# A change to a kernel

A Trainium2 kernel in raw Bass. Each change is traced through the code before it is run; then its result is given, and at the end why.

## The inputs

From the reference program:

~~~python
D_MODEL = 1024
BATCH = 1
SEQ = 1024
DEPTH = 2
DEC_BATCH = 8
DEC_SEQ = 8
PAST_LEN = 8192
PAGE_SIZE = 128
GLA_HEADS = 4
GLA_DK = 32
GLA_DV = 64
GLA_WIDTH = GLA_HEADS * GLA_DV
GLA_LOWRANK = 16
GLA_GATE_TAU = 16.0
GLA_CHUNK = 32
LRU_WIDTH = 256
LRU_BLOCKS = 4
LRU_BLOCK_W = LRU_WIDTH // LRU_BLOCKS
CONV_WIDTH = 4
LRU_C = 8.0
MLA_HEADS = 8
MLA_NOPE = 64
MLA_ROPE = 32
MLA_V = 64
MLA_WIDTH = MLA_HEADS * MLA_V
MLA_Q_LORA = 256
MLA_KV_LORA = 128
ROPE_THETA = 10000.0
ATTN_Q_BLOCK = 128
MIX_WIDTH = GLA_WIDTH + LRU_WIDTH + MLA_WIDTH
D_FF = -(-8 * D_MODEL // (3 * 256)) * 256
DEEPNORM_ALPHA = (2.0 * DEPTH) ** 0.25
DEEPNORM_BETA = (8.0 * DEPTH) ** -0.25
IN_SIZES = (GLA_HEADS * GLA_DK, GLA_HEADS * GLA_DK, GLA_WIDTH, GLA_WIDTH, GLA_LOWRANK,
            LRU_WIDTH, LRU_WIDTH, MLA_Q_LORA, MLA_KV_LORA, MLA_ROPE)
IN_COLS = sum(IN_SIZES)
kernel_name = 'hybrid_gla_rglru_mla_deepnorm_adaln_step'
~~~

The reference program's inputs, by name, type and shape:

~~~text
x_prompt: float32 [1, 1024, 1024]
x_sample: float32 [8, 8, 1024]
c_prompt: float32 [1, 1024]
c_sample: float32 [8, 1024]
state_gla: float32 [2, 8, 4, 32, 64]
state_lru: float32 [2, 8, 256]
state_conv: float32 [2, 8, 3, 256]
cache_ckv: float32 [2, 640, 128, 128]
cache_krope: float32 [2, 640, 128, 32]
page_table: int32 [8, 64]
ln_in_g: float32 [1024]
ln_in_b: float32 [1024]
w_ada: float32 [2, 1024, 6144]
b_ada: float32 [2, 6144]
w_in: float32 [2, 1024, 1712]
gla_w_gate: float32 [2, 16, 128]
gla_b_gate: float32 [2, 128]
gla_norm_g: float32 [2, 64]
lru_conv_w: float32 [2, 4, 256]
lru_conv_b: float32 [2, 256]
lru_w_a: float32 [2, 4, 64, 64]
lru_b_a: float32 [2, 256]
lru_w_x: float32 [2, 4, 64, 64]
lru_b_x: float32 [2, 256]
lru_lambda: float32 [2, 256]
mla_q_norm_g: float32 [2, 256]
mla_w_uq: float32 [2, 256, 8, 96]
mla_kv_norm_g: float32 [2, 128]
mla_w_uk: float32 [2, 128, 8, 64]
mla_w_uv: float32 [2, 128, 8, 64]
w_out: float32 [2, 1024, 1024]
ln1_g: float32 [2, 1024]
ln1_b: float32 [2, 1024]
ffn_w_gu: float32 [2, 1024, 5632]
ffn_w_down: float32 [2, 2816, 1024]
ln2_g: float32 [2, 1024]
ln2_b: float32 [2, 1024]
~~~

## The kernel

This version passes the check below. Parts that the changes do not touch are left out, as marked.

~~~python
from contextlib import ExitStack
import numpy as np
import concourse.bass as bass
from concourse import mybir
F32 = mybir.dt.float32
BF16 = mybir.dt.bfloat16
F32R = mybir.dt.float32r
I32 = mybir.dt.int32
ALU = mybir.AluOpType
ACT = mybir.ActivationFunctionType
AX = mybir.AxisListType
P = 128
D = 1024
KD = D // P
DEPTH = 2
assert DEPTH == 2
TP = 1024
SB, ST = 8, 8
TS = SB * ST
T = TP + TS
NBLK = 9
SMP = NBLK - 1
GROUPS = [(0, 384), (384, 384), (768, 320)]
PAST, PAGE = 8192, 128
H_GLA, DK, DV = 4, 32, 64
LOWRANK = 16
TAU = 16.0
GC = 32
LRU_C = 8.0
# ... lines 30 to 42 left out
CA = 512
# ... lines 44 to 46 left out
Q_CW, Q_CB, Q_BA, Q_BX, Q_LAM, Q_N = 80, 88, 90, 92, 94, 96
# ... lines 48 to 50 left out
def up(n):
    return -(-n // 32) * 32
# ... lines 53 to 92 left out
def build(nc, a, out, n_phys):
    ctx = ExitStack()
    with ctx:
        base0 = -(-nc.sbuf_base // 64) * 64
        def at(name, off, shape, dt=F32):
            return nc.alloc_sbuf_tensor_at(name, shape, dt, offset=base0 + off)[:]
        o_xt, o_ht, o_c = 0, KD * T * 4, 2 * KD * T * 4
        XT = at("xT", o_xt, [P, KD, T])
        HT = at("hT", o_ht, [P, KD, T])
# ... lines 102 to 108 left out
        PRM = at("params", o, [P, Q_N]); o += up(Q_N * 4)
        EPS = at("eps", o, [P, 2]); o += up(32)
# ... lines 111 to 116 left out
        RS = at("ln_rstd", o, [P, 2, 1]); o += up(32)
        TMPF = at("ffn_sample_tmp", o, [P, 2, TS]); o += up(2 * TS * 4)
        KRT = at("kr_sampleT", o, [ROPE, TS]); o += up(TS * 4)
        o_small = o
        o += 3072 + 1536 + 1152 + 160 + 512
        r1 = -(-o // 64) * 64
# ... lines 123 to 128 stand in the diff
        TOKA = at("gv_gg", o, [P, NBLK, CA]); o += up(NBLK * CA * 4)
        o_tokb = o
        TOKB = at("glr_dq_dkv_kr", o, [P, NBLK, CB]); o += up(NBLK * CB * 4)
        r2 = -(-o // 64) * 64
        end = nc.sbuf_usable_end - base0
# ... lines 134 to 136 left out
        def bank(i, n=1):
            return PSUM[:, i:i + n, :].rearrange("p b x -> p (b x)")
# ... lines 139 to 142 left out
        def sem(name):
            s = held[-1].enter_context(nc.semaphore(name))
            taken.append(s.num)
            return s
# ... lines 147 to 156 left out
        def run(stage, *args):
            with ExitStack() as own:
                held.append(own)
                before = len(taken)
                stage(*args)
                clear(taken[before:])
                held.pop()
        def chain(eng, name):
            s, n = sem(name), [0]
            def link(ins):
                n[0] += 1
                ins.then_inc(s, 1)
                eng.wait_ge(s, n[0])
            return link
        def bc(ap, n):
            return ap.unsqueeze(len(ap.shape)).to_broadcast(list(ap.shape) + [n])
        def ln_rows(pe, dve, act, src, tr, st, sq, rs, nm, lk):
# ... lines 174 to 182 left out
            if act is not None:
                def norm(blk):
# ... lines 185 to 187 left out
                    act.activation(Z[0:n, blk, :], v[0:n, :], ACT.Identity, bias=SD[0:n, blk % 2, 1:2],
                                   scale=RS[0:n, blk % 2, :]).then_inc(nm, 1)
# ... lines 190 to 312 left out
        def of(name, at=None):
            v = a[name] if name in a else out[name]
            names = "abcdefg"[:len(v.shape) - 1]
            return v[bass.ds(layer[0] if at is None else at, 1)].rearrange(f"o {' '.join(names)} -> (o {names[0]}) {' '.join(names[1:])}")
# ... lines 317 to 335 left out
                def _(sp):
                    load(sp, 0)
                    sp.dma_start(PRM[:, Q_ADA:Q_ADA + 48], a["params"][DEPTH - 1, :, Q_ADA:Q_ADA + 48]).then_inc(s_p, 16)
                @block.scalar
                def _(act):
                    load(act, 1)
                    for j in range(NA1):
                        act.wait_ge(s_acc, j + 1)
                        act.copy(AV1[:, j], bank(j)).then_inc(s_row, 1)
# ... lines 345 to 359 left out
                def _(dve):
                    dve.memset(bank(0, NA1), 0.0).then_inc(s_z, 1)
                    dve.wait_ge(s_p, 16)
                    dve.wait_ge(s_done, 1)
                    ada_vectors(dve, s_add, bank(4), 4 * NA1)
        WAN = at("w_ada_pair", o_ht + 4 * T * 4, [P, 2, 2, KD, P])
        AEV = at("ada_rows", (end - 1024) // 32 * 32, [P, 256])
        ADA_PAIRS, ADA_BLK = 24, 3
# ... lines 368 to 380 left out
        def ada_pair(pe, pairs, q, s_aw, s_ac, s_aa):
            if q:
                pe.wait_ge(s_ac, q)
                ada_turn(pe, pairs[q - 1])
            pe.wait_ge(s_aw[q % 2], 16 * (q // 2 + 1))
            for k in range(KD):
                ins = ada_quarter(pe, bank(6)[:, 0:256].rearrange("p (m n) -> p m n", m=2), WAN[:, q % 2, :, k, :], k)
            ins.then_inc(s_aa, 1)
        def ada_keep(act, q, s_aa, s_ac):
            act.wait_ge(s_aa, q + 1)
            act.copy(AEV, bank(6)[:, 0:256]).then_inc(s_ac, 1)
# ... lines 392 to 409 left out
        def stage_in():
# ... lines 411 to 420 left out
            with nc.Block() as block:
# ... lines 422 to 468 left out
                def read(eng, par, g):
# ... lines 470 to 477 left out
                    ps = bank(g % 8)
# ... lines 479 to 518 left out
                def _(dve):
                    def split(i):
                        dve.wait_ge(s_th, i + 1)
                        dve.tensor_tensor(WTL[i % 3].bitcast(F32R), WTR[i % 3], WTH[i % 3],
                                          ALU.subtract).then_inc(s_tl, 1)
                    for k in range(KD):
                        dve.wait_ge(s_hh, k + 1)
                        dve.tensor_tensor(HIL[:, k].bitcast(F32R), HT[:, k], HIN[:, k], ALU.subtract).then_inc(s_hl, 1)
# ... lines 527 to 538 left out
                            read(dve, 1, g)
                @block.gpsimd
# ... lines 541 to 552 stand in the diff
        H0 = at("lru_h0", o, [P, 2, SB]); o += up(2 * SB * 4)
# ... lines 554 to 688 stand in the diff
        SBD = at("gla_state_blocks", o, [P, 8, 256]); o += up(8 * 1024)
# ... lines 690 to 704 stand in the diff
            s_oc, s_k2, s_n, s_sq, s_sw, s_og, s_t, s_tc, s_td = (sem(x) for x in (
                "gla_o_copied", "sample_factors", "gla_rms_sum", "gla_rms_root", "gate_silu", "gla_gated", "gla_turned",
                "gla_turn_read_act", "gla_turn_read_dve"))
            s_aw = [sem("w_ada_pair_0_in"), sem("w_ada_pair_1_in")]
            s_aa, s_ac, s_at, s_av = sem("ada_rows_in_psum"), sem("ada_rows_kept"), sem("ada_turned"), sem("ada_ready")
            s_az = sem("ada_bank_zero")
            pairs = range(ADA_PAIRS)
            HALVES = [(0, 5), (5, NBLK)]
            turns = [(c, b0, b1) for b0, b1 in ((0, 4), (4, 5), (5, NBLK)) for c in range(2)]
            GCHUNKS = [(0, 4), (4, 8), (8, NBLK)]
            def chunks(blk):
                return P // GC if blk < SMP else SB
            def gate_rows(g):
                b0, b1 = GCHUNKS[g]
                return (P, (b1 - b0) * P) if g < 2 else (TS, P)
# ... lines 720 to 735 stand in the diff
                    pool.memset(TOKA[TS:P, SMP, :], 0.0).then_inc(s_z, 1)
                    pool.memset(OG[TS:P, SMP, :], 0.0).then_inc(s_z, 1)
                    pool.wait_ge(s_g1, 1)
                    pool.wait_ge(s_z, 2)
# ... lines 740 to 745 stand in the diff
                        for b in range(b0, b1):
                            n = rows(b)
                            ins = pe.transpose(bank(g)[0:LOWRANK, (b - b0) * P:(b - b0) * P + n], TOKB[0:n, b, 0:LOWRANK],
                                               CST[0:n, C_ID:C_ID + n])
# ... lines 750 to 759 stand in the diff
                                            start=True, stop=True)
                        ins.then_inc(s_gp, 1)
                    def cumulate(blk):
                        n, nch = rows(blk), chunks(blk)
                        cg, cl = (C_GP, C_LP) if blk < SMP else (C_GS, C_LS)
                        if blk:
                            pe.wait_ge(s_f, blk)
# ... lines 767 to 770 left out
                    def attend(blk):
                        n = rows(blk)
                        pe.wait_ge(s_f, blk + 1)
# ... lines 774 to 800 left out
                    def output(blk):
# ... lines 802 to 805 left out
                        for h in range(H_GLA):
                            pe.matmul(bank(3)[0:n, DV * h:DV * h + DV], AM[0:n, blk % 2, h, 0:n],
                                      TOKA[0:n, blk, DV * h:DV * h + DV], start=(h == 0), stop=True,
                                      skip_group_check=True)
                        pe.wait_ge(s_bd, blk + 1)
# ... lines 811 to 817 stand in the diff
                                                stop=True, skip_group_check=True)
                        ins.then_inc(s_o, 1)
                    def turn(g):
                        c, b0, b1 = turns[g]
                        for b in range(b0, b1):
                            n = rows(b)
# ... lines 824 to 843 stand in the diff
                        pe.wait_ge(s_og, 1 if g < 4 else 2)
# ... lines 845 to 847 left out
                def turned(eng, copy, par, done):
                    for g in range(par, len(turns), 2):
                        c, b0, b1 = turns[g]
                        w = min(b1 * P, T) - b0 * P
                        eng.wait_ge(s_t, g + 1)
# ... lines 853 to 875 stand in the diff
                        if blk == 0:
                            act.wait_ge(s_z, 4)
                        if blk == SMP:
                            act.wait_ge(s_si, 32)
                            act.wait_ge(s_o, SMP)
                        elif blk >= 2:
                            act.wait_ge(s_o, blk - 1)
# ... lines 883 to 890 left out
                    def exps(blk):
                        n, nch = rows(blk), chunks(blk)
                        x = EX[:, blk % 2]
                        if blk >= 2:
                            act.wait_ge(s_f, blk - 1)
                            act.wait_ge(s_s, blk - 1)
                        act.wait_ge(s_cum, blk + 1)
                        act.activation(x[:, 2, 0:n], bank(0)[:, n:2 * n], ACT.Exp)
                        act.activation(EG[:, blk % 2, 0:nch], bank(0)[:, 2 * n:2 * n + nch], ACT.Exp)
                        act.activation(x[0:n, 3, :], bank(1)[0:n, 0:P], ACT.Exp).then_inc(s_e, 1)
# ... lines 901 to 916 stand in the diff
                        act.activation(v, v, ACT.Sqrt, scale=1.0 / DV, bias=EPS[:, 1:2]).then_inc(s_sq, 1)
                    turned(act, act.copy, 1, s_tc)
                @block.vector
# ... lines 920 to 940 stand in the diff
                        x = EX[:, blk % 2]
                        dve.wait_ge(s_cum, blk + 1)
# ... lines 943 to 955 stand in the diff
                    def second(blk):
                        n, t0 = rows(blk), blk * P
                        x = EX[:, blk % 2]
                        dve.wait_ge(s_e, 2 * blk + 2)
# ... lines 960 to 963 left out
                        ins.then_inc(s_f, 1)
# ... lines 965 to 972 left out
                    def states(blk):
                        dve.wait_ge(s_u, blk + 1)
                        if blk == SMP:
                            dve.wait_ge(s_bd, NBLK)
                            lk(dve.tensor_tensor(SSC, SSC, bc(EG[:, blk % 2, 0:SB], DV), ALU.mult))
                            dve.tensor_tensor(SSC, SSC, bank(4).rearrange("p (b v) -> p b v", b=SB),
                                              ALU.add).then_inc(s_s, 1)
# ... lines 980 to 991 left out
                    def keep(blk):
                        n = rows(blk)
                        dve.wait_ge(s_o, blk + 1)
                        dve.tensor_copy(OG[0:n, blk, :], bank(3)[0:n, 0:256]).then_inc(s_oc, 1)
                    def squares(i):
                        b0, b1 = HALVES[i]
                        dve.wait_ge(s_oc, b1)
                        x = GX[:, 0:b1 - b0, :]
                        lk(dve.tensor_tensor(x, OG[:, b0:b1], OG[:, b0:b1], ALU.mult))
                        dve.tensor_reduce(GS[:, H_GLA * b0:H_GLA * b1], x.rearrange("p b (h v) -> p (b h) v", h=H_GLA),
                                          AX.X, ALU.add).then_inc(s_n, 1)
                    def gated(i):
                        b0, b1 = HALVES[i]
                        v = GS[:, H_GLA * b0:H_GLA * b1]
                        o4 = OG[:, b0:b1].rearrange("p b (h v) -> p (b h) v", h=H_GLA)
                        dve.wait_ge(s_sq, i + 1)
# ... lines 1008 to 1013 stand in the diff
                        if 1 <= s <= NBLK:
                            mask(s - 1)
                            states(s - 1)
                        if s < NBLK:
# ... lines 1018 to 1025 stand in the diff
                    ada_vectors(dve, s_av, bank(7), 48)
                    gated(1)
                    turned(dve, dve.tensor_copy, 0, s_td)
        o = r1
# ... lines 1030 to 1060 left out
        NM = at("mla_neg_max", o, [P, 2]); o += up(32)
        SUMS = at("mla_sums", o, [P, 4]); o += up(32)
        RTMP = at("rope_tmp", o, [P, 384]); o += up(384 * 4)
        assert o <= r1
        def stage_mla_prompt():
            s_ing, s_inw, s_inv, s_inq = sem("mla_norms_in"), sem("w_uk_in"), sem("w_uv_in"), sem("w_uq_in")
            s_out, s_z, s_gs = sem("mla_rows_stored"), sem("mla_zeroed"), sem("q_norm_scaled")
            s_sq, s_rt, s_kr, s_kv, s_dq = (sem(x) for x in (
# ... lines 1069 to 1073 left out
            s_sc, s_mx, s_ex, s_rc, s_pn = (sem(x) for x in (
                "scores_in_psum", "max_ready", "probs_ready", "sum_inverted", "probs_scaled"))
            s_pt, s_pc, s_o, s_or = (sem(x) for x in ("probs_turned", "probsT_ready", "o_in_psum", "o_read"))
# ... lines 1077 to 1458 left out
        NMR = at("dec_neg_max", o, [P, SB, NCH + 1]); o += up(SB * (NCH + 1) * 4)
        MXD = at("dec_max", o, [P, 2, 1]); o += up(8)
        ALR = at("dec_rescale", o, [P, NS]); o += up(NS * 4)
        LSP = at("dec_sum_part", o, [P, NS]); o += up(NS * 4)
# ... lines 1463 to 1483 left out
            def kept(n):
                s, i = divmod(n, KG)
                if i in A_GROUPS:
                    return s_ka, 3 * s + A_GROUPS.index(i) + 1
                return s_kd, 2 * s + D_GROUPS.index(i) + 1
# ... lines 1489 to 1713 left out
                def _(sp):
                    for k in range(KD):
                        sp.dma_start(WOR[:, k], of("w_out")[:, k]).then_inc(s_w[k], 16)
# ... lines 1717 to 1736 left out
                def _(act):
                    for k in range(KD):
                        act.copy(MXH[:, k].bitcast(F32R), HT[:, k]).then_inc(s_hh, 1)
                        act.wait_ge(s_w[k], 16)
                        act.copy(WOH[:, k].bitcast(F32R), WOR[:, k]).then_inc(s_wh, 1)
# ... lines 1742 to 1876 left out
        s_c, s_cv, s_prep = sem("consts_in"), sem("c_vectors"), sem("prepared")
        CROW = at("c_rows", r2, [9, D])
        SROW = at("silu_rows", r2 + D * 4, [9, D])
        with nc.Block() as block:
            @block.sync
            def _(sp):
                sp.dma_start(CST, a["consts"]).then_inc(s_c, 16)
                sp.dma_start(CROW, a["c_rows"]).then_inc(s_c, 16)
                sp.dma_start(IBASE, a["idx_base"]).then_inc(s_c, 16)
                sp.dma_start(PT, a["page_of"]).then_inc(s_c, 16)
                sp.dma_start(Z[:, 0:SMP, :], a["x_prompt"].rearrange("(b p) d -> p b d", p=P)).then_inc(s_c, 16)
                sp.dma_start(Z[0:TS, SMP, :], a["x_sample"]).then_inc(s_c, 16)
                sp.dma_start(PRM[:, Q_LN1G:Q_LN1G + 16], a["ln_in"]).then_inc(s_c, 16)
                sp.wait_ge(s_c, 7 * 16)
            @block.scalar
            def _(act):
                act.wait_ge(s_c, 7 * 16)
                act.activation(SROW, CROW, ACT.Silu).then_inc(s_cv, 1)
            @block.tensor
            def _(pe):
                pe.wait_ge(s_cv, 1)
                for c in range(KD):
                    ins = pe.transpose(bank(0)[:, c * 9:c * 9 + 9], SROW[:, c * P:c * P + P],
                                       CST[0:9, C_ID:C_ID + 9])
                ins.then_inc(s_cv, 1)
            @block.vector
            def _(dve):
# ... lines 1904 to 1913 left out
                dve.wait_ge(s_cv, 2)
                dve.tensor_copy(CTT.rearrange("p k n -> p (k n)"), bank(0)[:, 0:KD * 9]).then_inc(s_prep, 1)
        run(stage_ada)
        run(ln_back, Q_LN1G, Q_LN1B, None, "ln_in", (M_SH1, M_SC1))
# ... lines 1918 to 1924 stand in the diff
            run(stage_out)
            run(ln_back, Q_LN1G, Q_LN1B, XT, "ln1", (M_SH2, M_SC2))
            run(stage_ffn)
            run(ln_back, Q_LN2G, Q_LN2B, XT, "ln2", (M_SH1, M_SC1))
        s_y, s_yc, s_yo = sem("y_in_psum"), sem("y_rows"), sem("y_stored")
        with nc.Block() as block:
            @block.tensor
            def _(pe):
                for blk in range(NBLK):
                    n = rows(blk)
                    if blk >= 4:
                        pe.wait_ge(s_yc, blk - 3)
                    for c in range(KD):
                        ins = pe.transpose(bank(2 * (blk % 4), 2)[0:n, c * P:c * P + P],
                                           XT[:, c, blk * P:blk * P + n], ident)
                    ins.then_inc(s_y, 1)
            @block.scalar
            def _(act):
                for blk in range(NBLK):
                    n = rows(blk)
                    act.wait_ge(s_y, blk + 1)
                    act.mul(Z[0:n, blk, :], bank(2 * (blk % 4), 2)[0:n, :], 1.0 / ALPHA).then_inc(s_yc, 1)
            @block.sync
            def _(sp):
                for blk in range(NBLK):
                    n = rows(blk)
                    sp.wait_ge(s_yc, blk + 1)
                    dst = out["y_prompt"][blk * P:blk * P + P, :] if blk < SMP else out["y_sample"]
                    sp.dma_start(dst, Z[0:n, blk, :]).then_inc(s_yo, 16)
                sp.wait_ge(s_yo, NBLK * 16)
def kernel(**inputs):
# ... lines 1956 to 1971 left out
    w_lru = np.zeros((DEPTH, P, 2, 2, P), np.float32)
# ... lines 1973 to 2030 left out
    conv = np.transpose(g["conv_out"], (0, 3, 4, 2, 1)).reshape(DEPTH, 9, 3, 2 * P)
# ... lines 2032 to 2039 left out
~~~

## The check

Each version is built for the chip and then run in the instruction-level simulator with its race detector on. The run must end, and the outputs must be finite and agree with the reference within bounds. A version can fail by a data race, a semaphore race, a deadlock, NaN or inf, wrong values, a read of memory that it has not written, or a refusal by the build. The simulator fills memory that was never written with NaN and refuses most reads of bytes that still belong to an earlier tile.

## Change 1, to the kernel above

~~~diff
--- before.py
+++ after.py
@@ -123,6 +123,7 @@
         o = r1
         GQT = at("gqT", o, [P, T]); o += up(T * 4)
         GKT = at("gkT", o, [P, T]); o += up(T * 4)
+        o_lxp = o
         LXP = at("lx_prompt", o, [P, 2, TP + 3]); o += up(2 * (TP + 3) * 4 + 8)
         LXS = at("lx_sample", o, [P, 2, SB, ST + 3]); o += up(2 * SB * (ST + 3) * 4)
         LG = at("lgateT", o, [P, 2, T]); o += up(2 * T * 4)
@@ -541,12 +542,9 @@
                 def _(pool):
                     pool.wait_ge(s_mm, GT0)
                     pool.memset(LXP[:, :, 0:3], 0.0)
-        o = r2
-        XC = at("xc", o, [P, 2, T]); o += up(2 * T * 4)
-        LR = at("lru_r", o, [P, 2, T]); o += up(2 * T * 4)
-        LI = at("lru_i", o, [P, 2, T]); o += up(2 * T * 4)
-        LA = at("lru_a", o, [P, 2, T]); o += up(2 * T * 4)
-        LF = at("lru_f", o, [P, 2, T]); o += up(2 * T * 4)
+        LR, XC = HT[:, 0:2], HT[:, 2:4]
+        LA = at("lru_a", o_lxp, [P, 2, T])
+        o = o_small
         WLRU = at("w_lru", o, [P, 2, 2, P]); o += up(4 * P * 4)
         CVS = at("conv_state", o, [P, 2, SB, 3]); o += up(2 * SB * 3 * 4)
         CVO = at("conv_new", o, [P, 2, 9, 3]); o += up(2 * 27 * 4 + 8)
@@ -554,135 +552,17 @@
         HN = at("lru_hn", o, [P, 2, 9]); o += up(72 + 24)
         SPL = at("softplus", o, [P, 2, 2]); o += up(32)
         SP8 = at("softplus8", o, [P, 2]); o += up(32)
-        assert o <= end
-        def stage_lru():
-            s_in, s_st, s_out = sem("lru_weights_in"), sem("conv_state_placed"), sem("lru_stored")
-            s_xc, s_g, s_r, s_sp, s_l, s_e = (sem(x) for x in (
-                "xc_ready", "lru_gate_in_psum", "lru_sigmoid_done", "softplus_done", "decay_log", "decay_exp"))
-            s_f, s_sq, s_ix, s_h, s_ge, s_hn = (sem(x) for x in (
-                "lru_factor", "lru_root", "lru_ix", "lru_h", "lru_gelu", "lru_last"))
-            with nc.Block() as block:
-                @block.sync
-                def _(sp):
-                    sp.dma_start(WLRU, of("w_lru")).then_inc(s_in, 16)
-                    sp.dma_start(CVS, of("conv_state")).then_inc(s_in, 16)
-                    sp.dma_start(H0, of("lru_state")).then_inc(s_in, 16)
-                    sp.wait_ge(s_hn, 2)
-                    sp.dma_start(of("conv_out"), CVO).then_inc(s_out, 16)
-                    sp.dma_start(of("lru_out"), HN).then_inc(s_out, 16)
-                    sp.wait_ge(s_out, 32)
-                @block.gpsimd
-                def _(pool):
-                    pool.wait_ge(s_in, 48)
-                    lk = chain(pool, "lru_pool")
-                    lk(pool.tensor_copy(LXS[:, 0, :, 0:3], CVS[:, 0, :, :]))
-                    pool.tensor_copy(LXS[:, 1, :, 0:3], CVS[:, 1, :, :]).then_inc(s_st, 1)
-                    for c in range(2):
-                        lk(pool.tensor_copy(CVO[:, c, 0, :], LXP[:, c, TP:TP + 3]))
-                        ins = pool.tensor_copy(CVO[:, c, 1:9, :], LXS[:, c, :, ST:ST + 3])
-                        if c == 0:
-                            lk(ins)
-                    ins.then_inc(s_hn, 1)
-                    for c in range(2):
-                        pool.wait_ge(s_r, 4 * (c + 1) + 2 * (c + 1))
-                        pool.tensor_tensor(LI[:, c], LI[:, c], XC[:, c], ALU.mult).then_inc(s_ix, 1)
-                @block.tensor
-                def _(pe):
-                    pe.wait_ge(s_in, 48)
-                    g = 0
-                    for c in range(2):
-                        pe.wait_ge(s_xc, c + 1)
-                        for w in range(2):
-                            for t0, n in GROUPS:
-                                if g >= 6:
-                                    pe.wait_ge(s_r, g - 5)
-                                pe.matmul(bank(g % 6)[:, 0:n], WLRU[:, w, c, :], XC[:, c, t0:t0 + n],
-                                          start=True, stop=True).then_inc(s_g, 1)
-                                g += 1
-                @block.scalar
-                def _(act):
-                    g = 0
-                    lk = chain(act, "lru_act")
-                    lk(act.activation(SPL[:, 0, :], PRM[:, Q_LAM:Q_LAM + 2], ACT.Abs))
-                    lk(act.activation(SPL[:, 0, :], SPL[:, 0, :], ACT.Exp, scale=-1.0))
-                    act.activation(SPL[:, 1, :], SPL[:, 0, :], ACT.Ln, bias=1.0).then_inc(s_sp, 1)
-                    for c in range(2):
-                        for dst, b in ((LR, Q_BA), (LI, Q_BX)):
-                            for t0, n in GROUPS:
-                                act.wait_ge(s_g, g + 1)
-                                act.activation(dst[:, c, t0:t0 + n], bank(g % 6)[:, 0:n], ACT.Sigmoid,
-                                               bias=PRM[:, b + c:b + c + 1]).then_inc(s_r, 1)
-                                g += 1
-                    for c in range(2):
-                        act.wait_ge(s_l, c + 1)
-                        act.activation(LA[:, c], LR[:, c], ACT.Exp, scale=-1.0).then_inc(s_e, 1)
-                        act.wait_ge(s_e, 2 * c + 1)
-                        act.activation(LR[:, c], LR[:, c], ACT.Tanh).then_inc(s_e, 1)
-                    for c in range(2):
-                        act.wait_ge(s_f, c + 1)
-                        act.activation(LF[:, c], LF[:, c], ACT.Sqrt).then_inc(s_sq, 1)
-                    act.activation(LG[:, 0], LG[:, 0], ACT.Gelu_apprx_tanh).then_inc(s_ge, 1)
-                    act.activation(LG[:, 1], LG[:, 1], ACT.Gelu_apprx_tanh).then_inc(s_ge, 1)
-                @block.vector
-                def _(dve):
-                    lk = chain(dve, "lru_dve")
-                    dve.wait_ge(s_sp, 1)
-                    lk(dve.tensor_scalar(SP8, PRM[:, Q_LAM:Q_LAM + 2], -1.0, 0.0, ALU.mult, ALU.max))
-                    lk(dve.tensor_tensor(SP8, SP8, SPL[:, 1, :], ALU.add))
-                    lk(dve.tensor_scalar(SP8, SP8, LRU_C, None, ALU.mult))
-                    dve.wait_ge(s_st, 1)
-                    for c in range(2):
-                        y, ys = XC[:, c, 0:TP], XC[:, c, TP:T].rearrange("p (b t) -> p b t", b=SB)
-                        for kk in range(4):
-                            w = PRM[:, Q_CW + 4 * c + kk:Q_CW + 4 * c + kk + 1]
-                            x, xs = LXP[:, c, kk:kk + TP], LXS[:, c, :, kk:kk + ST]
-                            if kk == 0:
-                                b = PRM[:, Q_CB + c:Q_CB + c + 1]
-                                dve.tensor_scalar(y, x, w, b, ALU.mult, ALU.add)
-                                lk(dve.tensor_scalar(ys, xs, w, b, ALU.mult, ALU.add))
-                            elif kk < 3:
-                                dve.scalar_tensor_tensor(y, x, w, y, ALU.mult, ALU.add)
-                                lk(dve.scalar_tensor_tensor(ys, xs, w, ys, ALU.mult, ALU.add))
-                            else:
-                                dve.scalar_tensor_tensor(y, x, w, y, ALU.mult, ALU.add)
-                                dve.scalar_tensor_tensor(ys, xs, w, ys, ALU.mult, ALU.add).then_inc(s_xc, 1)
-                    for c in range(2):
-                        dve.wait_ge(s_r, 6 * c + 3)
-                        dve.tensor_scalar(LR[:, c], LR[:, c], SP8[:, c:c + 1], None, ALU.mult).then_inc(s_l, 1)
-                    for c in range(2):
-                        dve.wait_ge(s_e, 2 * c + 2)
-                        lk(dve.tensor_scalar(LF[:, c], LR[:, c], 1.0, None, ALU.add))
-                        lk(dve.reciprocal(LF[:, c], LF[:, c]))
-                        dve.scalar_tensor_tensor(LF[:, c], LR[:, c], 2.0, LF[:, c], ALU.mult,
-                                                 ALU.mult).then_inc(s_f, 1)
-                    for c in range(2):
-                        u, an = LF[:, c], LA[:, c]
-                        us = u[:, TP:T].rearrange("p (b t) -> p b t", b=SB)[:, :, 0]
-                        as_ = an[:, TP:T].rearrange("p (b t) -> p b t", b=SB)[:, :, 0]
-                        dve.wait_ge(s_sq, c + 1)
-                        dve.wait_ge(s_ix, c + 1)
-                        lk(dve.tensor_tensor(u, u, LI[:, c], ALU.mult))
-                        lk(dve.tensor_tensor(H0[:, c, :], H0[:, c, :], as_, ALU.mult))
-                        lk(dve.tensor_tensor(us, us, H0[:, c, :], ALU.add))
-                        lk(dve.memset(as_, 0.0))
-                        dve.tensor_tensor_scan(XC[:, c], an, u, 0.0, ALU.mult, ALU.add).then_inc(s_h, 1)
-                        dve.wait_ge(s_h, c + 1)
-                        dve.tensor_copy(HN[:, c, 0:1], XC[:, c, TP - 1:TP])
-                        ins = dve.tensor_copy(HN[:, c, 1:9], XC[:, c, TP:T].rearrange(
-                            "p (b t) -> p b t", b=SB)[:, :, ST - 1])
-                    ins.then_inc(s_hn, 1)
-                    for c in range(2):
-                        dve.wait_ge(s_ge, c + 1)
-                        dve.tensor_tensor(HT[:, 2 + c, :], LG[:, c], XC[:, c], ALU.mult)
+        assert o <= r1
         o = r2
         GB = at("log_forget", o, [P, NBLK, P]); o += up(NBLK * P * 4)
+        o_gx = o
         GX = at("gla_tmp", o, [P, 5, H_GLA * DV]); o += up(5 * 256 * 4)
         OG = at("gla_o", o, [P, NBLK, H_GLA * DV]); o += up(NBLK * 256 * 4)
         EX = at("gla_exps", o, [P, 2, 5, P]); o += up(10 * P * 4)
         EG = at("gla_chunk_decay", o, [P, 2, 8]); o += up(64)
         QB = at("gla_q_blocks", o, [P, 2, H_GLA, P]); o += up(1024 * 4)
         KP = at("gla_k_prime", o, [P, 2, P]); o += up(1024)
-        Q2 = at("gla_q_inter", o, [P, 2, P]); o += up(1024)
+        Q2 = at("gla_q_inter", o, [P, 3, P]); o += up(1536)
         K2 = at("gla_k_inter", o, [P, 2, P]); o += up(1024)
         AM = at("gla_attn", o, [P, 2, H_GLA, P]); o += up(4096)
         SR = at("gla_state_ring", o, [P, 12, DV]); o += up(12 * DV * 4)
@@ -690,15 +570,24 @@
         SSC = at("gla_sample_states", o, [P, SB, DV]); o += up(SB * DV * 4)
         GLT = at("glrT", o, [LOWRANK + 1, T])
         WG = at("gla_w_gate", o + up(T * 4), [LOWRANK + 1, P])
+        GN = at("gla_norm_g", o_small + 2880, [P, DV])
+        assert o_small + 2880 + 256 <= r1
+        LI = [at("lru_i_0", o, [P, T]), at("lru_i_1", o_gx, [P, T])]
+        LV = [at("lru_inv_0", o, [P, T]), at("lru_inv_1", o_gx, [P, T])]
         Q2M = at("gla_q_by_seq", o, [P, SB, TS]); o += up(SB * TS * 4)
         K2M = at("gla_k_by_seq", o, [TS, SB, P]); o += up(SB * P * 4)
-        GN = at("gla_norm_g", o, [P, DV]); o += up(256)
         GS = at("gla_rms", o, [P, NBLK * H_GLA]); o += up(NBLK * 16)
         assert o <= (end - 1024) // 32 * 32, (o, end)
         def stage_gla():
             s_in, s_si, s_out, s_z, s_g1 = sem("gla_in"), sem("gla_states_in"), sem("gla_stored"), sem("gla_zeroed"), sem("glrT_ones")
-            s_gt, s_gca, s_gcd, s_gp, s_a, s_ab = (sem(x) for x in (
-                "glrT_in_psum", "glrT_copied_act", "glrT_copied_dve", "gate_in_psum", "gate_abs_ln", "log_forget_ready"))
+            s_li, s_st, s_cv = sem("lru_weights_in"), sem("conv_state_placed"), sem("conv_rows_kept")
+            s_xc, s_g, s_r, s_sp, s_l, s_la, s_th, s_lv = (sem(x) for x in (
+                "xc_ready", "lru_gate_in_psum", "lru_sigmoid_done", "softplus_done", "decay_log", "decay_exp", "lru_tanh",
+                "lru_inverse"))
+            s_lf, s_lq, s_ix, s_h, s_ge, s_hn, s_mx = (sem(x) for x in (
+                "lru_factor", "lru_root", "lru_ix", "lru_h", "lru_gelu", "lru_last", "lru_mixed"))
+            s_gt, s_gc, s_gp, s_a, s_ab = (sem(x) for x in (
+                "glrT_in_psum", "glrT_copied", "gate_in_psum", "gate_abs_ln", "log_forget_ready"))
             s_cum, s_cl, s_e, s_f, s_at_, s_am, s_o, s_u, s_uh, s_s, s_bd = (sem(x) for x in (
                 "cumulated", "clamped", "gla_exp", "gla_factors", "attn_in_psum", "attn_masked",
                 "gla_o_in_psum", "update_in_psum", "update_half_in_psum", "states_ready", "state_blocks_ready"))
@@ -720,16 +609,23 @@
             with nc.Block() as block:
                 @block.sync
                 def _(sp):
+                    sp.dma_start(CVS, of("conv_state")).then_inc(s_li, 16)
                     sp.dma_start(WG[0:LOWRANK], of("gla_w_gate")).then_inc(s_in, 16)
                     sp.dma_start(WG[LOWRANK:LOWRANK + 1], of("gla_b_gate")).then_inc(s_in, 16)
+                    sp.dma_start(WLRU, of("w_lru")).then_inc(s_li, 16)
+                    sp.dma_start(H0, of("lru_state")).then_inc(s_li, 16)
                     sp.dma_start(GN, of("gla_norm_g").partition_broadcast(P)).then_inc(s_si, 16)
                     sp.dma_start(SSC, of("gla_state")).then_inc(s_si, 16)
                     ada_load(sp, pairs, s_aw, s_aa)
+                    sp.wait_ge(s_cv, 1)
+                    sp.dma_start(of("conv_out"), CVO).then_inc(s_out, 16)
+                    sp.wait_ge(s_hn, 1)
+                    sp.dma_start(of("lru_out"), HN).then_inc(s_out, 16)
                     sp.wait_ge(s_s, SMP)
                     sp.dma_start(of("gla_prompt"), SR[:, 4 * SMP % 12]).then_inc(s_out, 16)
                     sp.wait_ge(s_s, NBLK)
                     sp.dma_start(of("gla_sample"), SSC).then_inc(s_out, 16)
-                    sp.wait_ge(s_out, 32)
+                    sp.wait_ge(s_out, 64)
                 @block.gpsimd
                 def _(pool):
                     pool.memset(GLT, 1.0).then_inc(s_g1, 1)
@@ -740,6 +636,24 @@
                     pool.memset(SR[:, 0, :], 0.0)
                     pool.memset(QB, 0.0).then_inc(s_z, 1)
                     pool.memset(SBD, 0.0).then_inc(s_z, 1)
+                    pool.wait_ge(s_li, 48)
+                    lk = chain(pool, "lru_pool")
+                    lk(pool.tensor_copy(LXS[:, 0, :, 0:3], CVS[:, 0, :, :]))
+                    pool.tensor_copy(LXS[:, 1, :, 0:3], CVS[:, 1, :, :]).then_inc(s_st, 1)
+                    for c in range(2):
+                        lk(pool.tensor_copy(CVO[:, c, 0, :], LXP[:, c, TP:TP + 3]))
+                        ins = pool.tensor_copy(CVO[:, c, 1:9, :], LXS[:, c, :, ST:ST + 3])
+                        if c == 0:
+                            lk(ins)
+                    ins.then_inc(s_cv, 1)
+                    for c in range(2):
+                        pool.wait_ge(s_r, 6 * (c + 1))
+                        pool.tensor_tensor(XC[:, c], LI[c], XC[:, c], ALU.mult).then_inc(s_ix, 1)
+                    for c in range(2):
+                        pool.wait_ge(s_ge, c + 1)
+                        pool.wait_ge(s_h, c + 1)
+                        pool.wait_ge(s_hn, 1)
+                        pool.tensor_tensor(XC[:, c], LG[:, c], XC[:, c], ALU.mult).then_inc(s_mx, 1)
                 @block.tensor
                 def _(pe):
                     for g, (b0, b1) in enumerate(GCHUNKS):
@@ -750,10 +664,7 @@
                         ins.then_inc(s_gt, 1)
                     pe.wait_ge(s_in, 32)
                     for g, (b0, b1) in enumerate(GCHUNKS):
-                        if g == 1:
-                            pe.wait_ge(s_gcd, 1)
-                        else:
-                            pe.wait_ge(s_gca, g // 2 + 1)
+                        pe.wait_ge(s_gc, g + 1)
                         for b in range(b0, b1):
                             n = rows(b)
                             ins = pe.matmul(bank(3 + g)[0:n, (b - b0) * P:(b - b0) * P + P], GLT[:, b * P:b * P + n], WG,
@@ -811,7 +722,7 @@
                         for c in range(nch):
                             if blk < SMP:
                                 b = slice(GC * c, GC * c + GC)
-                                ins = pe.matmul(bank(3)[b, 0:256], Q2[:, blk % 2, b], SBD[:, blk % 2 * 4 + c, :],
+                                ins = pe.matmul(bank(3)[b, 0:256], Q2[:, blk % 3, b], SBD[:, blk % 2 * 4 + c, :],
                                                 start=False, stop=True, skip_group_check=True)
                             else:
                                 ins = pe.matmul(bank(3)[0:n, 0:256], Q2M[:, c, :], SBD[:, c, :], start=False,
@@ -824,20 +735,38 @@
                             ins = pe.transpose(bank(g % 3)[:, (b - b0) * P:(b - b0) * P + n], OG[0:n, b, c * P:c * P + P],
                                                CST[0:n, C_ID:C_ID + n])
                         ins.then_inc(s_t, 1)
+                    def lru_gates(c, w):
+                        pe.wait_ge(s_xc, c + 1)
+                        for i, (t0, n) in enumerate(GROUPS):
+                            k = 6 * c + 3 * w + i
+                            if k >= 4:
+                                pe.wait_ge(s_r, k - 3)
+                            pe.matmul(bank(2 + k % 4)[:, 0:n], WLRU[:, w, c, :], XC[:, c, t0:t0 + n],
+                                      start=True, stop=True).then_inc(s_g, 1)
+                    def pair(q):
+                        ada_pair(pe, pairs, q, s_aw, s_ac, s_aa)
+                    pe.wait_ge(s_az, 1)
+                    for q in range(3):
+                        pair(q)
                     pe.wait_ge(s_ab, len(GCHUNKS))
-                    pe.wait_ge(s_az, 1)
-                    q = 0
-                    for s in range(NBLK + 2):
+                    cumulate(0)
+                    pe.wait_ge(s_li, 48)
+                    for c in range(2):
+                        for w in range(2):
+                            lru_gates(c, w)
+                            pair(3 + 2 * c + w)
+                    for s in range(1, NBLK + 2):
                         if s < NBLK:
                             cumulate(s)
-                        for part in range(3):
-                            if part == 1 and 1 <= s <= NBLK:
-                                attend(s - 1)
-                            if part == 2 and s >= 2:
-                                output(s - 2)
-                            if q < len(pairs):
-                                ada_pair(pe, pairs, q, s_aw, s_ac, s_aa)
-                                q += 1
+                        if s <= NBLK:
+                            pair_1 = 2 * s + 5
+                            pair(pair_1) if pair_1 < len(pairs) else None
+                            if s == 1:
+                                pe.wait_ge(s_r, 12)
+                            attend(s - 1)
+                            pair(pair_1 + 1) if pair_1 + 1 < len(pairs) else None
+                        if s >= 2:
+                            output(s - 2)
                     pe.wait_ge(s_ac, len(pairs))
                     ada_turn(pe, pairs[-1]).then_inc(s_at, 1)
                     for g in range(len(turns)):
@@ -853,23 +782,31 @@
                         copy(HT[:, c, b0 * P:b0 * P + w], bank(g % 3)[:, 0:w]).then_inc(done, 1)
                 @block.scalar
                 def _(act):
-                    act.wait_ge(s_z, 1)
-                    act.activation(TOKA[:, :, 256:512], TOKA[:, :, 256:512], ACT.Silu).then_inc(s_sw, 1)
+                    lk = chain(act, "gla_act")
+                    lk(act.activation(SPL[:, 0, :], PRM[:, Q_LAM:Q_LAM + 2], ACT.Abs))
                     act.wait_ge(s_g1, 1)
-                    for g in (0, 2):
-                        b0, b1 = GCHUNKS[g]
+                    for g, (b0, b1) in enumerate(GCHUNKS):
                         w = min(b1 * P, T) - b0 * P
                         act.wait_ge(s_gt, g + 1)
-                        act.copy(GLT[0:LOWRANK, b0 * P:b0 * P + w], bank(g)[0:LOWRANK, 0:w]).then_inc(s_gca, 1)
-                    lk = chain(act, "gla_act")
+                        act.copy(GLT[0:LOWRANK, b0 * P:b0 * P + w], bank(g)[0:LOWRANK, 0:w]).then_inc(s_gc, 1)
                     gx = GX.rearrange("p b x -> p (b x)")
-                    for g, (b0, b1) in enumerate(GCHUNKS):
+                    def gate_tmp(g):
                         n, w = gate_rows(g)
-                        v = gx[0:n, b0 * P:b0 * P + w]
+                        return gx[0:n, GCHUNKS[g][0] * P:GCHUNKS[g][0] * P + w], bank(3 + g)[0:n, 0:w]
+                    lk(act.activation(SPL[:, 0, :], SPL[:, 0, :], ACT.Exp, scale=-1.0))
+                    for g in range(len(GCHUNKS)):
+                        v, ps = gate_tmp(g)
                         act.wait_ge(s_gp, g + 1)
-                        lk(act.activation(v, bank(3 + g)[0:n, 0:w], ACT.Abs))
-                        lk(act.activation(v, v, ACT.Exp, scale=-1.0))
+                        ins = act.activation(v, ps, ACT.Abs)
+                    lk(ins)
+                    for g in range(len(GCHUNKS)):
+                        v, _ = gate_tmp(g)
+                        ins = act.activation(v, v, ACT.Exp, scale=-1.0)
+                    lk(ins)
+                    for g in range(len(GCHUNKS)):
+                        v, _ = gate_tmp(g)
                         act.activation(v, v, ACT.Ln, bias=1.0).then_inc(s_a, 1)
+                    act.activation(SPL[:, 1, :], SPL[:, 0, :], ACT.Ln, bias=1.0).then_inc(s_sp, 1)
                     def blocks_of(blk):
                         if blk < SMP:
                             act.wait_ge(s_s, blk + 1)
@@ -901,16 +838,57 @@
                         act.wait_ge(s_cl, blk + 1)
                         act.activation(x[:, 1, 0:n], x[:, 0, 0:n], ACT.Exp, scale=-1.0)
                         act.activation(x[:, 4, 0:n], x[:, 0, 0:n], ACT.Exp).then_inc(s_e, 1)
-                    q = 0
-                    for s in range(NBLK + 2):
+                    def sigmoids(c, w):
+                        dst, b = ((LR[:, c], Q_BA), (LI[c], Q_BX))[w]
+                        for i, (t0, n) in enumerate(GROUPS):
+                            k = 6 * c + 3 * w + i
+                            act.wait_ge(s_g, k + 1)
+                            act.activation(dst[:, t0:t0 + n], bank(2 + k % 4)[:, 0:n], ACT.Sigmoid,
+                                           bias=PRM[:, b + c:b + c + 1]).then_inc(s_r, 1)
+                    def recurrence(s):
+                        for c in range(2):
+                            if s == 2:
+                                act.wait_ge(s_l, c + 1)
+                                act.wait_ge(s_cv, 1)
+                                act.activation(LA[:, c], LR[:, c], ACT.Exp, scale=-1.0).then_inc(s_la, 1)
+                            elif s == 3:
+                                act.wait_ge(s_la, c + 1)
+                                act.activation(LR[:, c], LR[:, c], ACT.Tanh).then_inc(s_th, 1)
+                            elif s == 6:
+                                act.wait_ge(s_lf, c + 1)
+                                act.activation(LR[:, c], LR[:, c], ACT.Sqrt).then_inc(s_lq, 1)
+                            elif s == 7:
+                                act.activation(LG[:, c], LG[:, c], ACT.Gelu_apprx_tanh).then_inc(s_ge, 1)
+                        if s == 4:
+                            act.wait_ge(s_th, 2)
+                            act.wait_ge(s_ix, 2)
+                            act.activation(LV[0], LR[:, 0], ACT.Ln, bias=1.0)
+                            lk(act.activation(LV[1], LR[:, 1], ACT.Ln, bias=1.0))
+                            act.activation(LV[0], LV[0], ACT.Exp, scale=-1.0)
+                            act.activation(LV[1], LV[1], ACT.Exp, scale=-1.0).then_inc(s_lv, 1)
+                        if s == 8:
+                            act.wait_ge(s_z, 1)
+                            act.activation(TOKA[:, :, 256:512], TOKA[:, :, 256:512], ACT.Silu).then_inc(s_sw, 1)
+                    def kept(q):
+                        ada_keep(act, q, s_aa, s_ac)
+                    for q in range(3):
+                        kept(q)
+                    exps(0)
+                    for c in range(2):
+                        for w in range(2):
+                            sigmoids(c, w)
+                            kept(3 + 2 * c + w)
+                    for s in range(1, NBLK + 2):
                         if s < NBLK:
                             exps(s)
-                        for part in range(3):
-                            if part == 2 and 1 <= s <= NBLK:
+                        if s <= NBLK:
+                            for q in range(2 * s + 5, min(2 * s + 7, len(pairs))):
+                                if q % 2 == 0:
+                                    blocks_of(s - 1)
+                                kept(q)
+                            if 2 * s + 6 >= len(pairs):
                                 blocks_of(s - 1)
-                            if q < len(pairs):
-                                ada_keep(act, q, s_aa, s_ac)
-                                q += 1
+                        recurrence(s)
                     for i, (b0, b1) in enumerate(HALVES):
                         v = GS[:, H_GLA * b0:H_GLA * b1]
                         act.wait_ge(s_n, i + 1)
@@ -920,21 +898,34 @@
                 def _(dve):
                     lk = chain(dve, "gla_dve")
                     dve.memset(bank(6)[:, 0:256], 0.0).then_inc(s_az, 1)
-                    dve.wait_ge(s_g1, 1)
-                    dve.wait_ge(s_gt, 2)
-                    dve.tensor_copy(GLT[0:LOWRANK, 512:1024], bank(1)[0:LOWRANK, :]).then_inc(s_gcd, 1)
+                    def conv(c, sample):
+                        y, ys = XC[:, c, 0:TP], XC[:, c, TP:T].rearrange("p (b t) -> p b t", b=SB)
+                        for kk in range(4):
+                            w = PRM[:, Q_CW + 4 * c + kk:Q_CW + 4 * c + kk + 1]
+                            x, xs = LXP[:, c, kk:kk + TP], LXS[:, c, :, kk:kk + ST]
+                            o_, i_ = (ys, xs) if sample else (y, x)
+                            if kk == 0:
+                                lk(dve.tensor_scalar(o_, i_, w, PRM[:, Q_CB + c:Q_CB + c + 1], ALU.mult, ALU.add))
+                            else:
+                                ins = dve.scalar_tensor_tensor(o_, i_, w, o_, ALU.mult, ALU.add)
+                                if kk < 3:
+                                    lk(ins)
+                        ins.then_inc(s_xc, 1) if sample else lk(ins)
+                    conv(0, False)
+                    dve.wait_ge(s_st, 1)
+                    conv(0, True)
+                    conv(1, False)
+                    conv(1, True)
                     gx, gb = GX.rearrange("p b x -> p (b x)"), GB.rearrange("p b x -> p (b x)")
                     for g, (b0, b1) in enumerate(GCHUNKS):
                         n, w = gate_rows(g)
                         dve.wait_ge(s_a, g + 1)
                         dve.scalar_tensor_tensor(gb[0:n, b0 * P:b0 * P + w], bank(3 + g)[0:n, 0:w], 0.0,
                                                  gx[0:n, b0 * P:b0 * P + w], ALU.min, ALU.subtract).then_inc(s_ab, 1)
-                    dve.wait_ge(s_sw, 1)
-                    dve.wait_ge(s_si, 32)
-                    gate = TOKA[:, :, 256:512].rearrange("p b (h v) -> p b h v", h=H_GLA)
-                    for h in range(H_GLA):
-                        dve.tensor_tensor(gate[:, :, h, :], gate[:, :, h, :], GN.unsqueeze(1).to_broadcast([P, NBLK, DV]),
-                                          ALU.mult)
+                    dve.wait_ge(s_sp, 1)
+                    lk(dve.tensor_scalar(SP8, PRM[:, Q_LAM:Q_LAM + 2], -1.0, 0.0, ALU.mult, ALU.max))
+                    lk(dve.tensor_tensor(SP8, SP8, SPL[:, 1, :], ALU.add))
+                    lk(dve.tensor_scalar(SP8, SP8, LRU_C, None, ALU.mult))
                     dve.wait_ge(s_z, 4)
                     def first(blk):
                         n, t0 = rows(blk), blk * P
@@ -943,13 +934,14 @@
                         dve.wait_ge(s_e, 2 * blk + 1)
                         dve.tensor_scalar(x[:, 0, 0:n], bank(0)[:, 0:n], 40.0, -40.0, ALU.min, ALU.max).then_inc(s_cl, 1)
                         if blk >= 2:
-                            dve.wait_ge(s_o, blk - 1)
                             dve.wait_ge(s_u, blk - 1)
-                        dve.tensor_tensor(Q2[:, blk % 2, 0:n], GQT[:, t0:t0 + n], x[:, 2, 0:n], ALU.mult)
+                        if blk >= 3:
+                            dve.wait_ge(s_o, blk - 2)
+                        dve.tensor_tensor(Q2[:, blk % 3, 0:n], GQT[:, t0:t0 + n], x[:, 2, 0:n], ALU.mult)
                         ins = dve.tensor_tensor(K2[0:n, blk % 2, :], bank(1)[0:n, P:2 * P], x[0:n, 3, :], ALU.mult)
                         if blk == SMP:
                             lk(ins)
-                            dve.tensor_tensor(Q2M, Q2[:, blk % 2, 0:n].unsqueeze(1).to_broadcast([P, SB, TS]),
+                            dve.tensor_tensor(Q2M, Q2[:, blk % 3, 0:n].unsqueeze(1).to_broadcast([P, SB, TS]),
                                               CST[:, C_CS:C_CS + 512].rearrange("p (b t) -> p b t", b=SB), ALU.mult)
                             dve.tensor_tensor(K2M, K2[0:TS, blk % 2, :].unsqueeze(1).to_broadcast([TS, SB, P]),
                                               bc(CST[0:TS, C_RM:C_RM + SB], P), ALU.mult).then_inc(s_k2, 1)
@@ -1008,6 +1000,39 @@
                         lk(dve.reciprocal(v, v))
                         lk(dve.tensor_tensor(o4, o4, bc(v, DV), ALU.mult))
                         dve.tensor_tensor(OG[:, b0:b1], OG[:, b0:b1], TOKA[:, b0:b1, 256:512], ALU.mult).then_inc(s_og, 1)
+                    def weighted_gate():
+                        dve.wait_ge(s_sw, 1)
+                        dve.wait_ge(s_si, 32)
+                        gate = TOKA[:, :, 256:512].rearrange("p b (h v) -> p b h v", h=H_GLA)
+                        for h in range(H_GLA):
+                            dve.tensor_tensor(gate[:, :, h, :], gate[:, :, h, :],
+                                              GN.unsqueeze(1).to_broadcast([P, NBLK, DV]), ALU.mult)
+                    def recurrence(s):
+                        for c in range(2):
+                            if s == 1:
+                                dve.wait_ge(s_r, 6 * c + 3)
+                                dve.tensor_scalar(LR[:, c], LR[:, c], SP8[:, c:c + 1], None, ALU.mult).then_inc(s_l, 1)
+                            elif s == 5:
+                                dve.wait_ge(s_lv, 1)
+                                dve.scalar_tensor_tensor(LR[:, c], LR[:, c], 2.0, LV[c], ALU.mult,
+                                                         ALU.mult).then_inc(s_lf, 1)
+                            elif s == 7 + c:
+                                u, an = LR[:, c], LA[:, c]
+                                us = u[:, TP:T].rearrange("p (b t) -> p b t", b=SB)[:, :, 0]
+                                as_ = an[:, TP:T].rearrange("p (b t) -> p b t", b=SB)[:, :, 0]
+                                dve.wait_ge(s_lq, c + 1)
+                                dve.wait_ge(s_ix, c + 1)
+                                lk(dve.tensor_tensor(u, u, XC[:, c], ALU.mult))
+                                lk(dve.tensor_tensor(H0[:, c, :], H0[:, c, :], as_, ALU.mult))
+                                lk(dve.tensor_tensor(us, us, H0[:, c, :], ALU.add))
+                                lk(dve.memset(as_, 0.0))
+                                dve.tensor_tensor_scan(XC[:, c], an, u, 0.0, ALU.mult, ALU.add).then_inc(s_h, 1)
+                                dve.wait_ge(s_h, c + 1)
+                                dve.tensor_copy(HN[:, c, 0:1], XC[:, c, TP - 1:TP])
+                                ins = dve.tensor_copy(HN[:, c, 1:9], XC[:, c, TP:T].rearrange(
+                                    "p (b t) -> p b t", b=SB)[:, :, ST - 1])
+                                if c == 1:
+                                    ins.then_inc(s_hn, 1)
                     for s in range(NBLK + 2):
                         if s < NBLK:
                             first(s)
@@ -1018,8 +1043,10 @@
                             second(s)
                         if s >= 2:
                             keep(s - 2)
-                        if s == 8:
+                        recurrence(s)
+                        if s == 9:
                             squares(0)
+                            weighted_gate()
                     gated(0)
                     squares(1)
                     dve.wait_ge(s_at, 1)
@@ -1918,7 +1945,6 @@
         with nc.Fori(0, DEPTH) as i_layer:
             layer[0] = i_layer
             run(stage_in)
-            run(stage_lru)
             run(stage_gla)
             run(stage_mla_prompt)
             run(stage_mla_sample)
~~~

### Trace

1. The diff, hunk by hunk.
- `o_lxp` names the start of LXP.
- LR, XC become HT[:, 0:2] and HT[:, 2:4]. LA lies over LXP/LXS. The small LRU tensors move to `o_small`.
- `stage_lru` goes. Q2 gets three slots, GN moves to `o_small + 2880`, and LI/LV lie over GLT and GX.
- Semaphores: `s_li, s_st, s_cv, s_xc, s_g, s_r, s_sp, s_l, s_la, s_th, s_lv, s_lf, s_lq, s_ix, s_h, s_ge, s_hn, s_mx` are new; `s_gc` replaces `s_gca/s_gcd`.
- sync: three more loads, two more stores, final wait 64.
- gpsimd: conv state, CVO, LI·XC, LG·XC.
- tensor: `lru_gates` in banks 2–5, pairs rescheduled.
- scalar: gate steps grouped by function, sigmoids, `recurrence`, Silu late.
- vector: conv, `recurrence`, `weighted_gate`, squares at s == 9.
- `run(stage_lru)` removed.

2. Small space. WLRU 2048, CVS 192 (2240), CVO 224 (2464), H0 64 (2528), HN 96 (2624), SPL 32, SP8 32: 2688, below GN at 2880. GN ends at 3136; the reserved area is 6432. Whether another tensor live here shares `o_small` stands in unprinted lines. The r2 region changes by +512 − 256 bytes; where it ends against `end` cannot be formed.

3. Does WAN reach XC? WAN starts at `o_ht + 4 * T * 4`, row 4 of HT, and holds 2·2·8·128·4 = 16384 of the remaining 17408 bytes. LR and XC are rows 0–3. Disjoint.

4. LA over LXP. LXP occupies 0–8224 bytes and LXS 8224–8928; LA is 0–8704, so it hits both. Readers are conv on vector and the CVO copies on gpsimd. Scalar's Exp waits `s_l, c + 1` and `s_cv, 1`. `s_l` is issued after both convs. The last op of conv(1, True) has only `s_xc` = 2; the tensor engine waits for that before the c = 1 gates, and scalar reached s == 2 only after their sigmoids (`s_g` up to 12). `s_cv` rides on the last CVO copy, its predecessors linked by `lk`. Every reader is ahead of the write.

5. LI[0] (4352 bytes) over GLT: the gate matmuls read GLT, and scalar waited `s_gp` 3 before. WG begins at 4352, just past it. LI[1] is 4352 of GX's 5120; vector's last gx read feeds `s_ab`, and `pe.wait_ge(s_ab, len(GCHUNKS))` precedes every LRU gate. LV reuses LI: `act.wait_ge(s_ix, 2)` follows gpsimd's last read of LI. Q2M/K2M (0–6144) are written at first(8), after vector's LV read at s == 5. GX is next used by squares at s == 9.

6. Gate banks. k = 0..11 use bank 2 + k % 4. k = 4 returns to bank 2 with `s_r` ≥ 1, k = 11 to bank 5 with `s_r` ≥ 8: sigmoid k−4 is done each time. Bank 2 earlier held glrT chunk 2, copied before `s_gc` 3; banks 3–5 were read before `s_ab` 3. cumulate(0) is in 0/1, pairs in 6 and 7. attend(0) comes after `pe.wait_ge(s_r, 12)`. The Trainium skill's PSUM page makes any two engines on one bank and quadrant an error; these waits separate them in every printed place.

7. Can the pair schedule lock? Tensor: gate matmuls, pairs 0–2, `s_ab`, cumulate(0), then gates interleaved with pairs 3–6. Scalar: gates, kept 0–2, exps(0), then sigmoids with kept 3–6. `s_ab` 3 needs vector's convs, which need `s_st` from gpsimd, which needs `s_li` 48; sync queues all those loads before `ada_load`. exps(0) meets first(0), which needs `s_sp` and `s_z` 4, neither behind it.
s = 1: cumulate(1) needs `s_f` 1, given in vector's s = 0. pair(7), attend(0), pair(8): scalar does kept(7), blocks_of(0), kept(8). blocks_of(0) needs `s_s` 1 from states(0), which needs attend(0), ahead of pair(8). Open.
s = 5: kept(15), blocks_of(4) with `s_o` ≥ 3 from output(2), at tensor's s = 4. Open.
s = 8: 21, blocks_of(7), 22. s = 9: range(23, 24) gives kept(23), then 24 ≥ 24 calls blocks_of(8), needing `s_o` 8, from output(7) after `s_bd` 8. All 24 pairs and 9 blocks occur once.

8. Recurrence waits across engines. Vector s = 1 gives `s_l`; scalar s = 2 Exp, s = 3 Tanh after `s_la` (so the in-place overwrite follows the Exp's read), s = 4 Ln/Exp; vector s = 5 waits `s_lv`; scalar s = 6 Sqrt; vector s = 7, 8 scan after `s_lq` and `s_ix`. Each wait looks back to an earlier step, or to scalar's previous one. gpsimd's `s_ix` needs only `s_r` 6 and 12. No cycle.

9. XC in place. gpsimd writes LI·XC after `s_r` 6(c+1), so all six gate matmuls of that half have read XC. The scan rewrites XC after linked reads. LG·XC waits `s_ge`, `s_h` and `s_hn` 1; `s_hn` comes from the last HN copy, for c = 1, issued after the c = 0 copies. `s_mx` has no waiter; HT's next reader is in a later stage, past the block's end.
The rows of LR are overwritten by `turned`, which waits `s_t`; its transposes wait `s_og`, which vector issues after both scans. Ordered.

10. Weakened wait in `first`: `s_o` ≥ blk − 2 instead of blk − 1. Q2 slot blk % 3 was read by output(blk − 3), exactly what is awaited. Did the old wait shield others? AM: mask(s − 1) overwrites what output(s − 3) read; first(s) waits `s_o` ≥ s − 2, and at s = 9 keep(6) at s = 8 already waited 7. SR: states(7) at s = 8 reuses slots read by blocks_of(4) and the first slot of blocks_of(5); keep(5) waited `s_o` 6, and output(5) needed `s_bd` 6. K2: `s_u` ≥ blk − 1. QB and KP: attend(blk − 2) precedes that update, lines partly unprinted. Nothing is exposed.

11. Arithmetic. Old: 1/(1 + tanh), times 2·tanh, sqrt. New: exp(−ln(1 + tanh)), same product, same sqrt; the argument lies in [1, 2). SP8 comes from Ln(1 + exp(−|λ|)) plus max(−λ, 0), as before. Sigmoid biases and group offsets match.

12. Late gate. Silu at scalar s = 8 touches columns 256:512, while matmuls read 0:256. `weighted_gate` waits `s_sw` and `s_si` 32; gated then passes `lk` links on later vector ops before reading TOKA. conv_out waits `s_cv`, lru_out waits `s_hn`; four stores give 64. H0 reaches vector through `s_li` → gpsimd → `s_st`. No GpSimd operand is in PSUM.

13. No fault followed from the printed lines. The riskiest access is scalar's write of LA over LXP/LXS, closed by `act.wait_ge(s_cv, 1)` with `s_l` and the preceding sigmoids. Left over: occupants of `o_small`, and the r2 assert with 256 more bytes. The forecast is a pass.

Verdict before the run: it passes the check (chance of passing: 82 in 100).

### Result

The version passed the check. It also gave the right result on a Trainium2 chip.

## Why change 1 passed

A near version failed with a data race:

~~~text
RaceCondition: Single-core race (core 0)
WRITE(hT_50) without proper synchronization with prior op WRITE(w_ada_pair_77) that updates w_ada_pair_0_in to 48, but this WRITE only waited on w_ada_pair_0_in >= 32. The prior op is SDMA packets on HWDGE queue of SP (qSPDynamicHW) engines 0,1,2,3,4,5,6,7,8,9,10,11,12,13,14,15 (#32 on engine 0).
[cut]
~~~

From that version to this one (the hunks that bear on the fault; 4 others are left out):

~~~diff
--- before.py
+++ after.py
@@ -543,6 +543,5 @@
                     pool.wait_ge(s_mm, GT0)
                     pool.memset(LXP[:, :, 0:3], 0.0)
-        XC, LR, LI = HT[:, 2:4], HT[:, 4:6], HT[:, 6:8]
-        LV = HT[:, 0:2]
+        LR, XC = HT[:, 0:2], HT[:, 2:4]
         LA = at("lru_a", o_lxp, [P, 2, T])
         o = o_small
@@ -557,4 +556,5 @@
         o = r2
         GB = at("log_forget", o, [P, NBLK, P]); o += up(NBLK * P * 4)
+        o_gx = o
         GX = at("gla_tmp", o, [P, 5, H_GLA * DV]); o += up(5 * 256 * 4)
         OG = at("gla_o", o, [P, NBLK, H_GLA * DV]); o += up(NBLK * 256 * 4)
@@ -573,4 +573,6 @@
         GN = at("gla_norm_g", o_small + 2880, [P, DV])
         assert o_small + 2880 + 256 <= r1
+        LI = [at("lru_i_0", o, [P, T]), at("lru_i_1", o_gx, [P, T])]
+        LV = [at("lru_inv_0", o, [P, T]), at("lru_inv_1", o_gx, [P, T])]
         Q2M = at("gla_q_by_seq", o, [P, SB, TS]); o += up(SB * TS * 4)
         K2M = at("gla_k_by_seq", o, [TS, SB, P]); o += up(SB * P * 4)
@@ -838,9 +840,9 @@
                         act.activation(x[:, 4, 0:n], x[:, 0, 0:n], ACT.Exp).then_inc(s_e, 1)
                     def sigmoids(c, w):
-                        dst, b = ((LR, Q_BA), (LI, Q_BX))[w]
+                        dst, b = ((LR[:, c], Q_BA), (LI[c], Q_BX))[w]
                         for i, (t0, n) in enumerate(GROUPS):
                             k = 6 * c + 3 * w + i
                             act.wait_ge(s_g, k + 1)
-                            act.activation(dst[:, c, t0:t0 + n], bank(2 + k % 4)[:, 0:n], ACT.Sigmoid,
+                            act.activation(dst[:, t0:t0 + n], bank(2 + k % 4)[:, 0:n], ACT.Sigmoid,
                                            bias=PRM[:, b + c:b + c + 1]).then_inc(s_r, 1)
                     def recurrence(s):
~~~

The easiest place to break was where the recurrence's large buffers go while weight pairs stream in. WAN starts at `o_ht + 4 * T * 4`, row 4 of HT, and fills 16384 of the last four rows' 17408 bytes. `LR, XC = HT[:, 0:2], HT[:, 2:4]` keeps HT's recurrence buffers in rows 0–3. LI and LV go to GLT's and GX's bytes through `LI = [at("lru_i_0", ...), at("lru_i_1", o_gx, ...)]` and the matching LV line.

The near version had `XC, LR, LI = HT[:, 2:4], HT[:, 4:6], HT[:, 6:8]`, so LR and LI lay over WAN. Its message reports a WRITE(hT_50) that had waited only for 32 on `w_ada_pair_0_in`, against a load raising it to 48. That is the third load of slot 0, pair 4. Slot 0 is 8192 bytes from row 4, wholly inside LR's 8704. The writer is likely a Sigmoid into `LR`: after kept(2), scalar has behind it only pair 2's wait, 16 * (2 // 2 + 1) = 32. The message does not name the instruction.

The rule comes from the code's addresses and the message: a write over bytes that an in-flight DMA fills needs that DMA to be complete, as its full count shows. Moving the buffers removes the overlap.

The trace in hindsight. The forecast was right. Step 3 decided it: WAN begins at row 4, LR and XC stop at row 3. Step 5 closed the other half, LI and LV over GLT and GX. The final step ranked LA over LXP/LXS as riskiest; the near version's run points to the WAN rows instead, which step 3 had already cleared. Steps 2, 6 and 10 rested partly on left-out lines: other occupants of `o_small`, the banks that attend uses, and the QB and KP accesses. The pass settles the space assert, since the build accepted 256 more bytes, and shows no checker-visible clash in those places; the chip result was also right.

To carry over. When a change places scratch in a reused buffer while weights are still streamed into a second tensor at an offset of that buffer, compute the byte range of both, and where they meet move the scratch, or require the wait for the latest load and for the last read of what it loaded, and make each later load there wait for the scratch's last use.
